# A change to a kernel

A Trainium2 kernel in raw Bass. Each change is traced through the code before it is run; then its result is given, and at the end why.

## The inputs

From the reference program:

~~~python
D_MODEL = 1024
BATCH = 1
SEQ = 512
DEPTH = 1
CHUNK = 64
D_MIX = D_MODEL
GM_GROUPS = 8
GM_GROUP_DIM = 64
GM_WIDTH = GM_GROUPS * GM_GROUP_DIM
GM_BLOCK = 128
DN_HEADS = 4
DN_HEAD_DIM = 128
DN_WIDTH = DN_HEADS * DN_HEAD_DIM
DN_CONV = 4
D_IN = 2 * GM_WIDTH + 4 * DN_WIDTH + 2 * DN_HEADS
D_FF = 2816
EPS = 1e-6
N_META = 16
BLOCK = 128
PAD = BLOCK - N_META
HEAD_DIM = 64
SB_HEADS = 8
SB_WIDTH = SB_HEADS * HEAD_DIM
SWA_Q_HEADS = 16
SWA_KV_HEADS = 2
SWA_GROUP = SWA_Q_HEADS // SWA_KV_HEADS
SWA_WIDTH = SWA_Q_HEADS * HEAD_DIM
SWA_KV_WIDTH = SWA_KV_HEADS * HEAD_DIM
WINDOW = 128
ROPE_THETA = 10000.0
RMS_EPS = 1e-6
SPLITS = (SB_WIDTH, SB_WIDTH, SB_WIDTH, SWA_WIDTH, SWA_KV_WIDTH, SWA_KV_WIDTH, SB_WIDTH, SWA_WIDTH, D_MODEL, D_MODEL)
IN_COLS = sum(SPLITS)
_drawn_inputs = setup_inputs
def setup_inputs(seed=0):
    out = dict(first_inputs(seed))
    for name, value in second_inputs(seed + 1).items():
        if name != "x":
            out[name + "_2"] = value
    return out
def setup_inputs(seed=0):
    import zlib
    import numpy as np
    out = dict(_drawn_inputs(seed))
    spreads = {}
    factors = {'gm_ln_g': 3.445,
     'gm_ln_b': 8.0,
     'dn_norm': 3.304,
     'ffn2_norm': 3.352,
     'norm_gain_2': 8.0,
     'attn_sinks_2': 8.0,
     'final_norm_gain_2': 2.702}
    for name, (base, spread) in spreads.items():
        noise = np.random.default_rng([zlib.crc32(name.encode()), seed]).standard_normal(out[name].shape)
        drawn = base * np.exp(spread * noise) if base else spread * noise
        out[name] = __import__('jax').numpy.asarray(drawn.astype(out[name].dtype))
    for name, factor in factors.items():
        out[name] = (out[name] * factor).astype(out[name].dtype)
    return out
~~~

## The kernel

This version passes the check below. Parts that the changes do not touch are left out, as marked.

~~~python
from contextlib import ExitStack
import numpy as np
import concourse.bass as bass
from concourse import mybir
P = 128
F32 = mybir.dt.float32
F32R = mybir.dt.float32r
ALU = mybir.AluOpType
ACT = mybir.ActivationFunctionType
AX_X = mybir.AxisListType.X
T = 512
D = 1024
KD = D // P
TT = T // P
FF = 2816
FP = FF // (2 * P)
SLAB = 2048
SC = SLAB // KD
META = 16
TM = META + T
CH = 64
# ... lines 22 to 24 left out
GG = 8
HD = 64
NEG = -1e30
V_FFN1, V_MIX, V_FFN2, V_FIN1, V_N2, V_DN, V_CONV = 0, 8, 16, 24, 32, 40, 41
ROWS = V_CONV + 48
V_FG2 = ROWS
# ... lines 31 to 35 left out
N_P2 = N_FFN2 + 3 * FP
# ... lines 37 to 40 left out
def constants():
# ... lines 42 to 44 left out
    ones = np.ones((P, P))
    base = [np.eye(P), ones, np.full((P, 8), 1e-6)]
# ... lines 47 to 52 left out
    half = HD // 2
# ... lines 54 to 70 left out
def program(nc, a, out):
    with ExitStack() as ctx:
        sem = lambda name: ctx.enter_context(nc.semaphore(name))
# ... lines 74 to 78 left out
        raw = sb("raw", [P, 2, SLAB])
        w_hi = sb("w_hi", [P, 2, SLAB], F32R)
        w_lo = sb("w_lo", [P, 2, SLAB], F32R)
        xT = sb("xT", [P, KD, T])
        xn_hi = sb("xn_hi", [P, KD, TM], F32R)
        xn_lo = sb("xn_lo", [P, KD, TM], F32R)
        base_c = sb("base_c", [P, 2 * P + 8])
        ident, ones, epsc = base_c[:, 0:P], base_c[:, P:2 * P], base_c[:, 2 * P:2 * P + 1]
        rows_at = cursor[0]
        rows = sb("rows", [P, P])
        cols = sb("cols", [P, P])
# ... lines 90 to 93 left out
        rtok = sb("rtok", [P, TT])
        sq = sb("sq", [P, 2, T])
        smalls_at = cursor[0]
        sumsq = sb("sumsq", [P, TM])
        gs = sb("gs", [P, 2, T])
# ... lines 99 to 110 left out
        meta_f = sb("meta_f", [P, KD, META])
# ... lines 112 to 118 left out
        qkv = sb("qkv", [P, 12, T])
# ... lines 120 to 141 left out
        S = sb("S", [P, 2, T])
# ... lines 143 to 145 left out
        wsT = sb("wsT", [P, GG, P])
# ... lines 147 to 175 left out
        Qs = sb("Qs", [P, 4, T])
        Ks = sb("Ks", [P, 4, TM])
# ... lines 178 to 183 left out
        Vw = sb("Vw", [P, TT, P])
# ... lines 185 to 193 left out
        kraw = sb("kraw", [P, TM])
# ... lines 195 to 216 left out
        banks = [ctx.enter_context(nc.psum_tensor(f"bank{i}", [P, 512], F32)) for i in range(8)]
        def quarters(ap):
            return ap.rearrange("p (a b) -> p a b", a=4)
        def over4(ap):
            return ap.unsqueeze(1).to_broadcast([P, 4, P])
# ... lines 222 to 228 stand in the diff
        xT_mm, x_ready, cols_ready = sem("xT_mm"), sem("x_ready"), sem("cols_ready")
        sq_done, acc_done, stat_mm, ln_done, rstd_done = (
            sem(s) for s in ("sq_done", "acc_done", "stat_mm", "ln_done", "rstd_done"))
        xhi_done, xlo_done, gain_done = sem("xhi_done"), sem("xlo_done"), sem("gain_done")
        rt_mm, rt_done, r4_st, r4_ln, f_done = sem("rt_mm"), sem("rt_done"), sem("r4_st"), sem("r4_ln"), sem("f_done")
        meta_act, meta_dve, meta_mm, meta_loaded = sem("meta_act"), sem("meta_dve"), sem("meta_mm"), sem("meta_loaded")
        out_done = sem("out_done")
        f_gate, f_up, f_silu, f_mul, f_hi, f_lo = (sem(s) for s in ("f_gate", "f_up", "f_silu", "f_mul", "f_hi", "f_lo"))
        mix_in, lnc_in = sem("mix_in"), sem("lnc_in")
        rw_done, conv_step, conv_done, qkv_done = sem("rw_done"), sem("conv_step"), sem("conv_done"), sem("qkv_done")
        ba_split, ba_mm, act_sm, dve_sm, cum_mm = sem("ba_split"), sem("ba_mm"), sem("act_sm"), sem("dve_sm"), sem("cum_mm")
        ws_mm, ws_done = sem("ws_mm"), sem("ws_done")
        l2sq, l2mm, l2rn, l2n, va_done = sem("l2sq"), sem("l2mm"), sem("l2rn"), sem("l2n"), sem("va_done")
# ... lines 242 to 252 left out
        ob_done, ob_sq, ob_mm, ob_rn, ob_nrm, yb_done, y_hi, y_lo = (
            sem(s) for s in ("ob_done", "ob_sq", "ob_mm", "ob_rn", "ob_nrm", "yb_done", "y_hi", "y_lo"))
        att_in, kr_mm, kr_st, kr_done, rot_mm, rp_st, rope_done = (
            sem(s) for s in ("att_in", "kr_mm", "kr_st", "kr_done", "rot_mm", "rp_st", "rope_done"))
        zm_mm, am_st, gm_st, z_mm, a_st, d_st, g_done, w_done, x_mm, e_done, pv_mm = (
            sem(s) for s in ("zm_mm", "am_st", "gm_st", "z_mm", "a_st", "d_st", "g_done", "w_done", "x_mm", "e_done", "pv_mm"))
        tm_done, wm_done, xm_mm, em_done, pvm_mm, o1_done, f2_ev = (
            sem(s) for s in ("tm_done", "wm_done", "xm_mm", "em_done", "pvm_mm", "o1_done", "f2_ev"))
        zsilu, bz_done = sem("zsilu"), sem("bz_done")
        z2_mm, s_st, s2_done, p2_done, n_st, pn_done, x2_mm, e2_done, pv2_mm, o2_done = (
# ... lines 263 to 268 stand in the diff
            return banks[(4 if s < 2 else 0) + t][:, SC * (s % 2):SC * (s % 2) + SC]
        def gain(q, d):
            at = (V_FFN1, V_MIX, V_FFN2, V_FG2)[q] + d
            return cols[:, at:at + 1]
        qT = lambda h: qkv[:, h]
# ... lines 274 to 279 stand in the diff
        def _(sp):
            def load(n, src, slot=None):
                slot = n % 2 if slot is None else slot
                if not isinstance(n, int) or n >= 2:
                    sp.wait_ge(split_done, n - 1)
                sp.dma_start(raw[:, slot, :].rearrange("p (k c) -> p k c", k=src.shape[1]), src).then_inc(slab_loaded[slot], 16)
            def ffn(n0, wg, wu, wd):
# ... lines 287 to 296 left out
                with sp.Fori(0, FP // 2) as j:
                    load(n1 + 2 * j, d[:, bass.ds(j * 4, 2), :], n1 % 2)
                    load(n1 + 2 * j + 1, d[:, bass.ds(j * 4 + 2, 2), :], (n1 + 1) % 2)
                load(n1 + FP - 1, d[:, 2 * FP - 2:2 * FP, :])
            def columns(n0, w, slabs):
                v = w.rearrange("(k p) c -> p k c", p=P)
                for i, s in enumerate(slabs):
# ... lines 304 to 313 stand in the diff
            sp.dma_start(mixm[:].rearrange("p a b -> p (a b)"), a["c_mix"]).then_inc(mix_in, 16)
            with nc.allow_non_contiguous_dma(reason="eight columns of a row"):
                sp.dma_start(wba[:], a["w_in"][0].rearrange("(k p) c -> p k c", p=P)[:, :, 3072:3080]).then_inc(mix_in, 16)
            sp.dma_start(wsraw[:], a["gm_w_s"][0].rearrange("g i j -> i g j")).then_inc(mix_in, 16)
            bsv = a["gm_b_s"][0].rearrange("(m two) i -> two m i", two=2)
            for half in range(2):
                sp.dma_start(bs[64 * half:64 * half + 64], bsv[half].partition_broadcast(64)).then_inc(mix_in, 16)
            columns(N_MIX + 2, a["w_in"][0], MIX_SLABS[2:7])
            sp.wait_ge(conv_done, 12)
            sp.dma_start(lnc[:, 0, :], a["gm_ln_g"][0].partition_broadcast(P)).then_inc(lnc_in, 16)
# ... lines 324 to 390 left out
        def _(act):
# ... lines 392 to 410 left out
            def ffn(base):
                def pair(i, guard):
                    for f in range(2):
                        act.wait_ge(f_gate, base + 2 * i + f + 1)
                        A(gs[:, f], gs[:, f], ACT.Silu).then_inc(f_silu, 1)
                    for f in range(2):
                        act.wait_ge(f_mul, base + 2 * i + f + 1)
# ... lines 418 to 426 stand in the diff
            act.dma_start(meta_in[:], a["meta_tokens_2"]).then_inc(meta_loaded, 16)
            act.dma_start(hvec[:, 0, :], a["dn_dt_bias"][0].partition_broadcast(P)).then_inc(hvec_in, 16)
            act.dma_start(hvec[:, 1, :], a["dn_a_log"][0].partition_broadcast(P)).then_inc(hvec_in, 16)
            act.dma_start(sinks[:], a["attn_sinks_2"][0].partition_broadcast(P)).then_inc(hvec_in, 16)
# ... lines 431 to 439 stand in the diff
            act.wait_ge(meta_loaded, 16)
            A(meta_sq[:], meta_in[:], ACT.Square, accum_out=tiny[0:META, 0:1]).then_inc(meta_act, 1)
            act.wait_ge(meta_act, 1)
# ... lines 443 to 450 stand in the diff
            act.wait_ge(mix_in, 80)
# ... lines 452 to 458 stand in the diff
                    act.wait_ge(ba_mm, 2)
                    A(hp(s_e), ba[:, 0:4], ACT.Exp, scale=-1.0).then_inc(act_sm, 1)
                    act.wait_ge(dve_sm, 2)
                    A(s_t, s_a, ACT.Abs).then_inc(act_sm, 1)
                    act.wait_ge(act_sm, 2)
                    A(s_t, s_t, ACT.Exp, scale=-1.0).then_inc(act_sm, 1)
                    act.wait_ge(act_sm, 3)
                    A(s_t, s_t, ACT.Ln, bias=1.0).then_inc(act_sm, 1)
                    A(s_ea[:, 0:4], hvec[:, 1], ACT.Exp).then_inc(act_sm, 1)
                    act.wait_ge(dve_sm, 7)
                    A(s_eg, s_c[:, 0], ACT.Exp).then_inc(act_sm, 1)
# ... lines 470 to 494 stand in the diff
                    A(vtok[:, t, (b // 2) * SC:(b // 2 + 1) * SC], banks[(6, 7, 0, 1)[b]][:, (t % 2) * SC:(t % 2 + 1) * SC],
                      ACT.Gelu_apprx_tanh, scale=rtok[:, t:t + 1]).then_inc(va_done, 1)
            act.preload_act_table_set("natural_log_exp_and_others")
            for h in range(H):
# ... lines 499 to 502 left out
                else:
                    act.wait_ge(l2n, 8)
# ... lines 505 to 509 left out
                for part, bias in ((0, s_ngc), (1, s_c[:, 0])):
                    act.wait_ge(arg_done, 2 * h + part + 1)
                    for p in range(4):
                        e = (sq, hf)[h % 2][:, part, p * P:(p + 1) * P]
                        A(e, e, ACT.Exp,
                          bias=bias[:, 4 * h + p:4 * h + p + 1]).then_inc(exp_done, 1)
# ... lines 516 to 566 left out
            A(gs[:, 1], gs[:, 1], ACT.Ln, bias=epsc, scale=1.0 / D).then_inc(r4_ln, 1)
            act.wait_ge(r4_ln, 1)
            A(gs[:, 1], gs[:, 1], ACT.Exp, scale=-0.5).then_inc(r4_ln, 1)
            act.wait_ge(rt_done, 2)
            for s in range(2):
                for t in range(TT):
                    if t % 2 == 0:
# ... lines 574 to 582 stand in the diff
                act.wait_ge(zm_mm, half + 1)
                A(sq[:, 0, 256 * half:256 * half + 256], banks[2 + half][:, 0:256], ACT.Abs).then_inc(am_st, 1)
            act.wait_ge(am_st, 2)
            A(sq[:, 0], sq[:, 0], ACT.Exp, scale=-1.0).then_inc(am_st, 1)
            act.wait_ge(am_st, 3)
            A(sq[:, 0], sq[:, 0], ACT.Ln, bias=1.0).then_inc(am_st, 1)
# ... lines 589 to 686 left out
        def _(dve):
# ... lines 688 to 712 left out
            def token_factor(n):
                dve.wait_ge(rt_mm, n)
                V.tensor_copy(rtok[:], banks[7][:, 0:TT]).then_inc(rt_done, 1)
            def ffn(base, n0, q):
                def pair(i, guard):
# ... lines 718 to 722 left out
                    for f in range(2):
# ... lines 724 to 727 left out
                        dve.wait_ge(f_silu, base + 2 * i + f + 1)
                        dve.wait_ge(f_up, base + 2 * i + f + 1)
                        V.tensor_tensor(hf[:, f], hf[:, f], gs[:, f], ALU.mult).then_inc(f_mul, 1)
                    for f in range(2):
                        dve.wait_ge(f_mul, base + 2 * i + f + 1)
                        dve.wait_ge(f_hi, base + 2 * i + f + 1)
                        at = bass.ds(2 * i + f, 1) if guard else slice(f, f + 1)
                        V.tensor_tensor(h_lo[:, at, :].rearrange("p a t -> p (a t)"), hf[:, f],
# ... lines 736 to 741 stand in the diff
                    if d < KD:
                        dve.wait_ge(eighths, 8 * (n0 + 3 * FP - 1) + d + 1)
                        V.scalar_tensor_tensor(out=xT[:, d], in0=banks[(d + 4) % 8][:], scalar=0.5, in1=xT[:, d],
# ... lines 745 to 754 stand in the diff
                    V.tensor_copy(xT[:, d], banks[d][:]).then_inc(x_ready, 1)
# ... lines 756 to 774 stand in the diff
            V.tensor_tensor(wba_lo[:, 0:KD * 8], wba[:].rearrange("p k c -> p (k c)"), wba_hi[:, 0:KD * 8].bitcast(F32), ALU.subtract).then_inc(ba_split, 1)
# ... lines 776 to 787 stand in the diff
                    dve.wait_ge(conv_done, j - 1)
                V.tensor_tensor(rw[:, j % 2, 3:3 + T], banks[j % 4][:], rstd[:], ALU.mult).then_inc(rw_done, 1)
                dve.wait_ge(rw_done, j + 1)
                if j >= 2:
                    dve.wait_ge(qkv_done, j - 1)
                acc = hf[:, j % 2]
                tap = lambda i: cols[:, V_CONV + 12 * i + j:V_CONV + 12 * i + j + 1]
                dve.wait_ge(conv_step, 3 * j + 1)
                V.tensor_scalar(acc, rw[:, j % 2, 0:T], tap(0), None, ALU.mult).then_inc(conv_step, 1)
                for i in range(1, 4):
# ... lines 798 to 807 stand in the diff
                    dve.wait_ge(ba_mm, 2)
                    dve.wait_ge(act_sm, 1)
                    V.tensor_tensor(hp(s_a), ba[:, 4:8], head4(hvec[:, 0]), ALU.add).then_inc(dve_sm, 1)
                    V.tensor_scalar(s_e, s_e, 1.0, None, ALU.add).then_inc(dve_sm, 1)
                    dve.wait_ge(dve_sm, 3)
                    V.reciprocal(s_beta, s_e).then_inc(dve_sm, 1)
                    dve.wait_ge(act_sm, 5)
                    V.scalar_tensor_tensor(out=s_t, in0=s_a, scalar=0.0, in1=s_t, op0=ALU.max, op1=ALU.add).then_inc(dve_sm, 1)
                    dve.wait_ge(dve_sm, 5)
                    V.scalar_tensor_tensor(out=hp(s_g), in0=hp(s_t), scalar=-1.0, in1=head4(s_ea[:, 0:4]), op0=ALU.mult, op1=ALU.mult).then_inc(dve_sm, 1)
                    dve.wait_ge(cum_mm, 1)
                    V.tensor_copy(s_c.rearrange("p a b -> p (a b)"), banks[5][:, 0:64]).then_inc(dve_sm, 1)
                    dve.wait_ge(dve_sm, 7)
                    V.tensor_scalar(s_ngc, s_c[:, 0], -1.0, None, ALU.mult).then_inc(dve_sm, 1)
# ... lines 822 to 831 stand in the diff
                at = slice(4 * h, 4 * h + 4)
                e = (sq, hf)[h % 2]
                dve.wait_ge(kt_mm, h + 1)
# ... lines 835 to 943 left out
            V.tensor_tensor(gs[:, 1], banks[5][:], rstd[:], ALU.mult).then_inc(r4_st, 1)
            dve.wait_ge(r4_st, 1)
            V.tensor_tensor(gs[:, 1], gs[:, 1], rstd[:], ALU.mult).then_inc(r4_st, 1)
            V.memset(factor[:, 0:META], 1.0).then_inc(f_done, 1)
            dve.wait_ge(r4_ln, 2)
            V.tensor_tensor(factor_t, rstd[:], gs[:, 1], ALU.mult).then_inc(f_done, 1)
            dve.wait_ge(f_done, 2)
            for j in range(4):
                dve.wait_ge(eighths, 8 * N_P2 + 4 * j + 4)
# ... lines 953 to 961 stand in the diff
                        V.scalar_tensor_tensor(out=xT[:, d], in0=xT[:, d], scalar=cols[:, V_FIN1 + d:V_FIN1 + d + 1], in1=rstd[:],
                                               op0=ALU.mult, op1=ALU.mult).then_inc(x_ready, 1)
                    dve.wait_ge(att_in, 32)
                for half in range(2):
                    hc = slice(264 * half, 264 * half + 264)
                    V.tensor_tensor(dst[:, hc], banks[2 * (j % 2) + half][:, 0:264], factor[:, hc], ALU.mult).then_inc(pq_ev, 1)
            def rope_k(g):
# ... lines 969 to 976 left out
                for half in range(2):
                    hc = slice(264 * half, 264 * half + 264)
                    dve.wait_ge(kr_st, 4 * g + 2 * half + 2)
                    V.tensor_tensor(Kw[:, g, hc], Kw[:, g, hc], hf[:, half, 0:264], ALU.add).then_inc(kr_done, 1)
            def q_ev(j):
                dve.wait_ge(eighths, 8 * (N_P2 + 7) + 4 * j + 4)
# ... lines 983 to 988 stand in the diff
            for j in range(8):
# ... lines 990 to 996 stand in the diff
                    dve.wait_ge(rope_done, j - 1)
                V.tensor_tensor(hf[:, j % 2], banks[(6, 4)[j % 2]][:], sinT[:, META:], ALU.mult).then_inc(rp_st, 1)
                V.tensor_tensor(Qw[:, j], gs[:, j % 2], cosT[:, META:], ALU.mult).then_inc(rp_st, 1)
# ... lines 1000 to 1003 left out
            def gate_ev(t):
                dve.wait_ge(eighths, 8 * (N_P2 + 11) + 4 * t + 4)
# ... lines 1006 to 1136 left out
        def _(pe):
            mm1 = nc.tensor.matmul
            def three(bank, hi, lo, rhi, rlo, start, stop):
                mm1(bank, hi, rhi, start=start, stop=False)
                mm1(bank, hi, rlo, start=False, stop=False)
                return mm1(bank, lo, rhi, start=False, stop=stop)
            def feature_steps(n, f, k0, k1, bank):
                slot = n % 2
                if k0 == 0 and f == 0:
                    pe.wait_ge(split_done, n + 1)
                for k in range(k0, k1):
                    c = k * SC + f * P
                    ins = three(bank[:], w_hi[:, slot, c:c + P], w_lo[:, slot, c:c + P], xn_hi[:, k, META:TM], xn_lo[:, k, META:TM], k == 0, k == KD - 1)
                    if k % 2:
                        ins.then_inc(eighths, 1)
            def stat(q):
                pe.wait_ge(acc_done, 8 * q + 8 if q < 3 else 40)
                ins = mm1(banks[4][:], ones, sums, start=True, stop=True)
                if q == 3:
                    ins = mm1(banks[5][:], ones, sums2, start=True, stop=True)
                ins.then_inc(stat_mm, 1)
            def token_factor(from_):
# ... lines 1159 to 1179 stand in the diff
                                pe.wait_ge(freed, base + 2 * i + f - 1)
                            for k in range(KD):
                                c = k * SC + f * P
                                ins = three(banks[2 * part + f][:], w_hi[:, slot, c:c + P], w_lo[:, slot, c:c + P],
# ... lines 1184 to 1191 stand in the diff
                with pe.Fori(1, FP) as i:
                    pair(i, False)
                n1 = n0 + 2 * FP
                def down(m, slot, first, last):
                    pe.wait_ge(split_done, n1 + m + 1)
                    pe.wait_ge(f_lo, base + 2 * m + 2)
                    for d in range(KD):
                        if first and d == 4:
                            pe.wait_ge(f_gate, base + 2 * FP)
# ... lines 1201 to 1214 left out
            pe.wait_ge(consts, 16)
            def turn(t, d, done):
                ins = nc.tensor.transpose(banks[d][:, t * P:(t + 1) * P], xload[:, t, d * P:(d + 1) * P], ident)
                if done:
                    ins.then_inc(xT_mm, 1)
            for t in range(TT - 1):
# ... lines 1221 to 1228 stand in the diff
            pe.wait_ge(cols_ready, 1)
# ... lines 1230 to 1255 stand in the diff
                        ins = nc.tensor.transpose(banks[6 + g // 4][:, (g % 4) * P:(g % 4 + 1) * P], wsraw[:, g], ident)
                    ins.then_inc(ws_mm, 1)
                if j == 3:
                    pe.wait_ge(ba_split, 4)
                    for k in range(KD):
                        c = slice(8 * k, 8 * k + P)
                        ins = three(banks[4][:], wba_hi[:, c], wba_lo[:, c], xn_hi[:, k, META:TM], xn_lo[:, k, META:TM], k == 0, k == KD - 1)
# ... lines 1263 to 1273 left out
            def token_tile(n, t, bank, c0):
                c = slice(META + t * P, META + (t + 1) * P)
                for k in range(KD):
                    w = slice(k * SC, (k + 1) * SC)
                    o = bank[:, c0:c0 + SC]
                    mm1(o, xn_hi[:, k, c], w_hi[:, n % 2, w], start=k == 0, stop=False)
                    mm1(o, xn_hi[:, k, c], w_lo[:, n % 2, w], start=False, stop=False)
                    ins = mm1(o, xn_lo[:, k, c], w_hi[:, n % 2, w], start=False, stop=k == KD - 1)
# ... lines 1282 to 1293 stand in the diff
                    pe.wait_ge(ws_done, 2) if j == 0 else pe.wait_ge(rw_done, 12)
                token_tile(n, t, banks[(6, 7, 0, 1)[j // 2]], SC * (j % 2))
            pe.wait_ge(l2n, 8)
            pe.wait_ge(va_done, 4)
# ... lines 1298 to 1417 left out
            for h in range(H):
# ... lines 1419 to 1425 left out
                mm1(banks[4 + h % 2][:], ones, sq[:, h % 2], start=True, stop=True).then_inc(ob_mm, 1)
            for m in range(4):
                out_steps(m, 4, KD)
            for m in range(4, KD):
                if m % 2 == 0:
                    pe.wait_ge(split_done, N_OUT1 + m // 2 + 1)
                pe.wait_ge(x_ready, 16 + m - 3)
# ... lines 1433 to 1441 stand in the diff
            pe.wait_ge(f_done, 2)
            token_factor(factor_t)
            def key_tile(n, f, b):
                for half in range(2):
                    hc = slice(264 * half, 264 * half + 264)
                    for k in range(KD):
                        c = k * SC + f * P
                        ins = three(banks[b + half][:, 0:264], w_hi[:, n % 2, c:c + P], w_lo[:, n % 2, c:c + P], xn_hi[:, k, hc], xn_lo[:, k, hc], k == 0, k == KD - 1)
                        if half and k % 2:
                            ins.then_inc(eighths, 1)
            def value_tile(n, t, o, f0, width, incs):
                c = slice(0, P) if t is None else slice(META + t * P, META + (t + 1) * P)
                for k in range(KD):
                    w = slice(k * SC + f0, k * SC + f0 + width)
                    mm1(o, xn_hi[:, k, c], w_hi[:, n % 2, w], start=k == 0, stop=False)
                    mm1(o, xn_hi[:, k, c], w_lo[:, n % 2, w], start=False, stop=False)
                    ins = mm1(o, xn_lo[:, k, c], w_hi[:, n % 2, w], start=False, stop=k == KD - 1)
                    if incs and (k + 1) % (KD // incs) == 0:
                        ins.then_inc(eighths, 1)
# ... lines 1461 to 1466 left out
            for s in range(2):
                n = N_P2 + 4 + s
                pe.wait_ge(split_done, n + 1)
                if s:
                    pe.wait_ge(pt_ev, 5)
                value_tile(n, None, banks[6][:, 0:SC], 0, SC, 0)
                for t in range(TT):
                    value_tile(n, t, banks[4 + t // 2][:, SC * (t % 2):SC * (t % 2) + SC], 0, SC, 2)
            n = N_P2 + 6
            pe.wait_ge(split_done, n + 1)
# ... lines 1477 to 1503 stand in the diff
                if j == 1:
                    pe.wait_ge(kr_done, 2)
                    rotate_k(1)
            rotate_q(7)
            gate_at = [0]
            def gate_steps(count):
                for i in range(gate_at[0], gate_at[0] + count):
                    t, k = i // KD, i % KD
                    if k == 0:
                        if t >= 2:
                            pe.wait_ge(f2_ev, t - 1)
                        else:
                            pe.wait_ge(rope_done, 8)
# ... lines 1517 to 1529 stand in the diff
                    h, t = u // 4, u % 4
                    r, j, n = slice(HD * (h % 2), HD * (h % 2) + HD), h // 2, (t + 1) * P
# ... lines 1532 to 1538 stand in the diff
                if 0 <= u < 32:
                    h, t = u // 4, u % 4
                    pe.wait_ge(w_done, u + 1)
                    if u >= 2:
                        pe.wait_ge(e_done, u - 1)
                    for b in range(t + 1):
                        ins = nc.tensor.transpose(banks[2 + u % 2][:, b * P:(b + 1) * P], w3(u)[:, b * P:(b + 1) * P], ident)
# ... lines 1546 to 1689 left out
~~~

## The check

Each version is built for the chip and then run in the instruction-level simulator with its race detector on. The run must end, and the outputs must be finite and agree with the reference within bounds. A version can fail by a data race, a semaphore race, a deadlock, NaN or inf, wrong values, a read of memory that it has not written, or a refusal by the build. The simulator fills memory that was never written with NaN and refuses most reads of bytes that still belong to an earlier tile. The race detector takes semaphore waits and drains, with what follows from them, as order. Queue order serves between TensorE's matmuls and transposes, except in the row-tile case below; on another engine it does not order a compute instruction's write after an earlier compute instruction's read, whatever the distance. It also counts as data races, when nothing orders them, two engines on one PSUM bank and 32-partition quadrant, reads included; two matmuls from different row tiles of one tiling mode into one bank and quadrant; and two Pool instructions in which different Q7 cores both read or both write the same 16 partitions, the cores being counted from each operand's start partition. A wait on an engine's compute instruction covers its earlier compute instructions. Most reads of SBUF or PSUM bytes last written under another tensor's name are refused, padding included.

## Change 1, to the kernel above

~~~diff
--- before.py
+++ after.py
@@ -222,7 +222,7 @@
         def per_block(ap):
             return ap.unsqueeze(2).to_broadcast([P, 4, P])
         x_loaded = [sem(f"x_loaded{t}") for t in range(TT)]
-        consts, hvec_in, rows_in = sem("consts"), sem("hvec_in"), sem("rows_in")
+        consts, hvec_in, rows_in, row0_in = sem("consts"), sem("hvec_in"), sem("rows_in"), sem("row0_in")
         slab_loaded = [sem("slab_loaded0"), sem("slab_loaded1")]
         hi_done, split_done = sem("hi_done"), sem("split_done")
         eighths = sem("eighths")
@@ -263,6 +263,7 @@
             sem(s) for s in ("z2_mm", "s_st", "s2_done", "p2_done", "n_st", "pn_done", "x2_mm", "e2_done", "pv2_mm", "o2_done"))
         a_hi, a_lo, sb_ev, sw_st, mg_done, mghi_done, mglo_done = (
             sem(s) for s in ("a_hi", "a_lo", "sb_ev", "sw_st", "mg_done", "mghi_done", "mglo_done"))
+        vw_mm = sem("vw_mm")
         pq_ev, pt_ev, th_done = sem("pq_ev"), sem("pt_ev"), sem("th_done")
         fsq_done, fsum_done, fln_done, ost_v = sem("fsq_done"), sem("fsum_done"), sem("fln_done"), sem("ost_v")
         def out_bank(s, t):
@@ -274,6 +275,7 @@
         kT = lambda h: qkv[:, 4 + h]
         vT = lambda h: qkv[:, 8 + h]
         atT, Lm = kT, vT
+        vwf = gs[:].rearrange("p a b -> p (a b)")[:, 0:TM]
         w3 = lambda u: (gs[:, 0], gs[:, 1], hf[:, 0])[u % 3]
         block = ctx.enter_context(nc.Block())
         @block.sync
@@ -304,10 +306,11 @@
                     load(n0 + i, v[:, :, s * SC:(s + 1) * SC])
             xv = a["x"].rearrange("b (t p) d -> (b p) t d", p=P)
             wg1 = a["ffn1_w_gate"][0].rearrange("(k p) f -> p k f", p=P)
+            load(0, wg1[:, :, 0:SC])
+            sp.dma_start(rows[V_FFN1:V_FFN1 + 8, :], a["ffn1_norm"].rearrange("b (k p) -> (b k) p", p=P)).then_inc(row0_in, 16)
             sp.dma_start(base_c[:], a["c_base"]).then_inc(consts, 16)
             for t in range(TT):
                 sp.dma_start(xload[:, t, :], xv[:, t, :]).then_inc(x_loaded[t], 16)
-            load(0, wg1[:, :, 0:SC])
             ffn(N_FFN1, a["ffn1_w_gate"][0], a["ffn1_w_up"][0], a["ffn1_w_down"][0])
             columns(N_MIX, a["w_in"][0], MIX_SLABS[0:2])
             sp.wait_ge(eighths, 8 * N_MIX)
@@ -418,9 +421,15 @@
                         dst = h_hi[:, bass.ds(2 * i + f, 1), :] if guard else h_hi[:, f:f + 1, :]
                         nc.scalar.copy(dst.rearrange("p a t -> p (a t)"), hf[:, f]).then_inc(f_hi, 1)
                 pair(0, False)
+                if base == 0:
+                    act.wait_ge(meta_dve, 2)
+                    nc.scalar.copy(xn_hi[:, :, 0:META], meta_f[:]).then_inc(meta_act, 1)
                 with act.Fori(1, FP) as i:
                     pair(i, True)
-            for name, r, n in (("ffn1_norm", V_FFN1, 8), ("mix_norm", V_MIX, 8), ("ffn2_norm", V_FFN2, 8), ("norm_gain_2", V_N2, 8), ("dn_norm", V_DN, 1)):
+            act.preload_act_table_set("natural_log_exp_and_others")
+            act.wait_ge(slab_loaded[0], 16)
+            nc.scalar.copy(w_hi[:, 0], raw[:, 0]).then_inc(hi_done, 1)
+            for name, r, n in (("mix_norm", V_MIX, 8), ("ffn2_norm", V_FFN2, 8), ("norm_gain_2", V_N2, 8), ("dn_norm", V_DN, 1)):
                 act.dma_start(rows[r:r + n, :], a[name].rearrange("b (k p) -> (b k) p", p=P)).then_inc(rows_in, 16)
             act.dma_start(rows[V_FIN1:V_FIN1 + 8, :], a["final_norm"].rearrange("(k p) -> k p", p=P)).then_inc(rows_in, 16)
             act.dma_start(rows[V_CONV:V_CONV + 48, :], a["dn_conv_w"][0].rearrange("j (c p) -> (j c) p", p=P)).then_inc(rows_in, 16)
@@ -431,9 +440,6 @@
             act.wait_ge(cols_ready, 1)
             for d in range(KD):
                 high(0, d)
-                if d == 3:
-                    act.wait_ge(slab_loaded[0], 16)
-                    nc.scalar.copy(w_hi[:, 0], raw[:, 0]).then_inc(hi_done, 1)
             for d in range(KD):
                 square(0, d)
             root(0)
@@ -443,8 +449,6 @@
             A(tiny[0:META, 1:2], tiny[0:META, 0:1], ACT.Ln, bias=epsc[0:META], scale=1.0 / D).then_inc(meta_act, 1)
             act.wait_ge(meta_act, 2)
             A(tiny[0:META, 2:3], tiny[0:META, 1:2], ACT.Exp, scale=-0.5).then_inc(meta_act, 1)
-            act.wait_ge(meta_dve, 2)
-            nc.scalar.copy(xn_hi[:, :, 0:META], meta_f[:]).then_inc(meta_act, 1)
             act.wait_ge(hvec_in, 48)
             ffn(0)
             norm(1)
@@ -452,7 +456,7 @@
             nc.scalar.copy(wba_hi[:, 0:KD * 8], wba[:].rearrange("p k c -> p (k c)")).then_inc(ba_split, 1)
             act.preload_act_table(ACT.Silu)
             for j in range(12):
-                if j == 7:
+                if j == 8:
                     act.preload_act_table_set("natural_log_exp_and_others")
                     hp = lambda ap: ap.rearrange("p (h t) -> p h t", h=4)
                     ba = banks[5][:, 0:32].rearrange("p (t c) -> p c t", c=8)
@@ -470,25 +474,24 @@
                     act.wait_ge(dve_sm, 9)
                     A(s_kd, s_kd, ACT.Exp).then_inc(act_sm, 1)
                     A(egl[:], s_c[:, 2:4], ACT.Exp).then_inc(act_sm, 1)
+                    def l2_root(i):
+                        act.wait_ge(l2mm, i + 1)
+                        if i >= 2:
+                            act.wait_ge(l2n, i - 1)
+                        A(gs[:, i % 2], banks[4 + i % 2][:], ACT.Ln, bias=epsc).then_inc(l2rn, 1)
+                        act.wait_ge(l2rn, 2 * i + 1)
+                        A(gs[:, i % 2], gs[:, i % 2], ACT.Exp, scale=-0.5).then_inc(l2rn, 1)
+                    for i in range(9):
+                        if i < 8:
+                            act.wait_ge(qkv_done, i + 1)
+                            if i >= 2:
+                                act.wait_ge(l2mm, i - 1)
+                            A(sq[:, i % 2], qkv[:, i], ACT.Square).then_inc(l2sq, 1)
+                        if i:
+                            l2_root(i - 1)
                     act.preload_act_table(ACT.Silu)
                 act.wait_ge(conv_done, j + 1)
                 A(qkv[:, j], hf[:, j % 2], ACT.Silu).then_inc(qkv_done, 1)
-            act.preload_act_table_set("natural_log_exp_and_others")
-            def l2_root(j):
-                act.wait_ge(l2mm, j + 1)
-                if j >= 2:
-                    act.wait_ge(l2n, j - 1)
-                A(gs[:, j % 2], banks[4 + j % 2][:], ACT.Ln, bias=epsc).then_inc(l2rn, 1)
-                act.wait_ge(l2rn, 2 * j + 1)
-                A(gs[:, j % 2], gs[:, j % 2], ACT.Exp, scale=-0.5).then_inc(l2rn, 1)
-            for j in range(9):
-                if j < 8:
-                    act.wait_ge(qkv_done, j + 1)
-                    if j >= 2:
-                        act.wait_ge(l2mm, j - 1)
-                    A(sq[:, j % 2], qkv[:, j], ACT.Square).then_inc(l2sq, 1)
-                if j:
-                    l2_root(j - 1)
             for b in range(4):
                 act.wait_ge(eighths, 8 * (N_MIX + 6) + 4 * b + 4)
                 for t in range(2 * (b % 2), 2 * (b % 2) + 2):
@@ -574,9 +577,8 @@
                         act.wait_ge(eighths, 8 * (N_P2 + 4 + s) + 2 * t + 4)
                     nc.scalar.mul(Vs[:, t, s * SC:(s + 1) * SC], banks[4 + t // 2][:, SC * (t % 2):SC * (t % 2) + SC], rtok[:, t:t + 1]).then_inc(pt_ev, 1)
                 nc.scalar.copy(Vm[:, s * SC:(s + 1) * SC], banks[6][0:META, 0:SC]).then_inc(pt_ev, 1)
-            act.wait_ge(eighths, 8 * (N_P2 + 6) + 8)
-            for t in range(TT):
-                nc.scalar.mul(Vw[:, t], banks[4][:, t * P:(t + 1) * P], rtok[:, t:t + 1]).then_inc(pt_ev, 1)
+            act.wait_ge(vw_mm, 2)
+            nc.scalar.copy(Vw[:].rearrange("p a b -> p (a b)"), banks[4][:]).then_inc(pt_ev, 1)
             nc.scalar.copy(Vwm[:], banks[6][0:META, 0:P]).then_inc(pt_ev, 1)
             act.preload_act_table_set("natural_log_exp_and_others")
             for half in range(2):
@@ -736,6 +738,8 @@
                                         h_hi[:, at, :].bitcast(F32).rearrange("p a t -> p (a t)"), ALU.subtract).then_inc(f_lo, 1)
                 dve.wait_ge(rstd_done, q + 1)
                 pair(0, False)
+                if q == 0:
+                    meta_split()
                 with dve.Fori(1, FP) as i:
                     pair(i, True)
                 for d in range(KD + 1):
@@ -745,10 +749,11 @@
                                                op0=ALU.mult, op1=ALU.add).then_inc(x_ready, 1)
                     if d:
                         norm_step(q + 1, d - 1)
+            dve.wait_ge(hi_done, 1)
+            V.tensor_tensor(w_lo[:, 0], raw[:, 0], w_hi[:, 0].bitcast(F32), ALU.subtract).then_inc(split_done, 1)
             dve.wait_ge(xT_mm, 1)
-            V.tensor_copy(cols[:, 0:ROWS], banks[7][:, 0:ROWS]).then_inc(cols_ready, 1)
+            V.tensor_copy(cols[:, 0:KD], banks[7][:, 0:KD]).then_inc(cols_ready, 1)
             dve.wait_ge(cols_ready, 1)
-            V.tensor_tensor(cols[:, V_FG2:V_FG2 + KD], cols[:, V_FIN1:V_FIN1 + KD], cols[:, V_N2:V_N2 + KD], ALU.mult).then_inc(cols_ready, 1)
             for d in range(KD + 1):
                 if d < KD:
                     dve.wait_ge(xT_mm, d + 2)
@@ -756,19 +761,20 @@
                 if d:
                     dve.wait_ge(x_ready, d)
                     low(0, d - 1)
-                if d == 4:
-                    dve.wait_ge(hi_done, 1)
-                    V.tensor_tensor(w_lo[:, 0], raw[:, 0], w_hi[:, 0].bitcast(F32), ALU.subtract).then_inc(split_done, 1)
             for d in range(KD):
                 add_square(0, d)
             dve.wait_ge(meta_act, 3)
             V.tensor_scalar(meta_in[:], meta_in[:], tiny[0:META, 2:3], None, ALU.mult).then_inc(meta_dve, 1)
-            dve.wait_ge(meta_mm, 1)
-            V.tensor_tensor(meta_f[:], banks[5][:, 0:KD * META].rearrange("p (k m) -> p k m", k=KD),
-                            cols[:, V_N2:V_N2 + KD].unsqueeze(2).to_broadcast([P, KD, META]), ALU.mult).then_inc(meta_dve, 1)
-            dve.wait_ge(meta_act, 4)
-            dve.wait_ge(meta_dve, 2)
-            V.tensor_tensor(xn_lo[:, :, 0:META], meta_f[:], xn_hi[:, :, 0:META].bitcast(F32), ALU.subtract).then_inc(meta_dve, 1)
+            def meta_split():
+                dve.wait_ge(meta_mm, 1)
+                V.tensor_copy(cols[:, KD:ROWS], banks[6][:, KD:ROWS]).then_inc(cols_ready, 1)
+                dve.wait_ge(cols_ready, 2)
+                V.tensor_tensor(cols[:, V_FG2:V_FG2 + KD], cols[:, V_FIN1:V_FIN1 + KD], cols[:, V_N2:V_N2 + KD], ALU.mult).then_inc(cols_ready, 1)
+                V.tensor_tensor(meta_f[:], banks[5][:, 0:KD * META].rearrange("p (k m) -> p k m", k=KD),
+                                cols[:, V_N2:V_N2 + KD].unsqueeze(2).to_broadcast([P, KD, META]), ALU.mult).then_inc(meta_dve, 1)
+                dve.wait_ge(meta_act, 4)
+                dve.wait_ge(meta_dve, 2)
+                V.tensor_tensor(xn_lo[:, :, 0:META], meta_f[:], xn_hi[:, :, 0:META].bitcast(F32), ALU.subtract).then_inc(meta_dve, 1)
             ffn(0, N_FFN1, 0)
             dve.wait_ge(mix_in, 80)
             dve.wait_ge(ba_split, 1)
@@ -776,12 +782,6 @@
             for w in (wba_hi, wba_lo):
                 V.memset(w[:, KD * 8:wba_w].bitcast(F32), 0.0).then_inc(ba_split, 1)
             V.memset(rw[:, :, 0:3], 0.0).then_inc(conv_step, 1)
-            token_factor(1)
-            dve.wait_ge(ws_mm, 1)
-            for half in range(2):
-                V.tensor_copy(wsT[:, 4 * half:4 * half + 4].rearrange("p g i -> p (g i)"), banks[6 + half][:]).then_inc(ws_done, 1)
-            dve.wait_ge(ws_done, 2)
-            V.memset(wsT[CH:P, :, 0:CH], 0.0).then_inc(ws_done, 1)
             for j in range(12):
                 dve.wait_ge(eighths, 8 * N_MIX + 4 * j + 4)
                 if j >= 2:
@@ -798,10 +798,18 @@
                     dve.wait_ge(conv_step, 3 * j + i + 1)
                     V.scalar_tensor_tensor(out=acc, in0=rw[:, j % 2, i:i + T], scalar=tap(i), in1=acc, op0=ALU.mult, op1=ALU.add)\
                         .then_inc(conv_done if i == 3 else conv_step, 1)
+                if j == 3:
+                    token_factor(1)
+                if j == 5:
+                    dve.wait_ge(ws_mm, 1)
+                    for half in range(2):
+                        V.tensor_copy(wsT[:, 4 * half:4 * half + 4].rearrange("p g i -> p (g i)"), banks[6 + half][:]).then_inc(ws_done, 1)
+                    dve.wait_ge(ws_done, 2)
+                    V.memset(wsT[CH:P, :, 0:CH], 0.0).then_inc(ws_done, 1)
                 if j == 4:
                     dve.wait_ge(ba_mm, 1)
                     V.tensor_tensor(baf[:], banks[4][0:8, :], rstd[0:8, :], ALU.mult).then_inc(dve_sm, 1)
-                if j == 6:
+                if j == 7:
                     hp = lambda ap: ap.rearrange("p (h t) -> p h t", h=4)
                     head4 = lambda ap: ap.unsqueeze(2).to_broadcast([P, 4, 4])
                     ba = banks[5][:, 0:32].rearrange("p (t c) -> p c t", c=8)
@@ -822,10 +830,11 @@
                     V.tensor_tensor(s_kd, s_c[:, 1], s_c[:, 0], ALU.subtract).then_inc(dve_sm, 1)
                     dve.wait_ge(act_sm, 6)
                     V.tensor_tensor(s_be, s_beta, s_eg, ALU.mult).then_inc(dve_sm, 1)
-            for j in range(8):
-                dve.wait_ge(l2rn, 2 * j + 2)
-                V.scalar_tensor_tensor(out=qkv[:, j], in0=qkv[:, j], scalar=P ** -0.5 if j < 4 else 1.0, in1=gs[:, j % 2],
-                                       op0=ALU.mult, op1=ALU.mult).then_inc(l2n, 1)
+                if j == 9:
+                    for i in range(8):
+                        dve.wait_ge(l2rn, 2 * i + 2)
+                        V.scalar_tensor_tensor(out=qkv[:, i], in0=qkv[:, i], scalar=P ** -0.5 if i < 4 else 1.0, in1=gs[:, i % 2],
+                                               op0=ALU.mult, op1=ALU.mult).then_inc(l2n, 1)
             dve.wait_ge(act_sm, 8)
             dve.wait_ge(dve_sm, 10)
             for h in range(H):
@@ -953,9 +962,9 @@
                 V.scalar_tensor_tensor(out=Qs[:, j], in0=banks[j][:], scalar=0.125, in1=factor_t, op0=ALU.mult, op1=ALU.mult).then_inc(pq_ev, 1)
                 if j == 0:
                     token_factor(2)
-            for j in range(5):
-                dst = Ks[:, j] if j < 4 else kraw[:]
-                dve.wait_ge(eighths, 8 * (N_P2 + 2) + 4 * j + 4 if j < 4 else 8 * (N_P2 + 6) + 4)
+            for j in range(6):
+                dst = Ks[:, j] if j < 4 else kraw[:] if j == 4 else vwf
+                dve.wait_ge(eighths, 8 * (N_P2 + 2) + 4 * j + 4 if j < 4 else 8 * (N_P2 + 6) + 4 * (j - 4) + 4)
                 if j == 4:
                     dve.wait_ge(sq_done, 40)
                     for d in range(KD):
@@ -983,6 +992,8 @@
                 if j >= 2:
                     dve.wait_ge(rot_mm, j - 1)
                     dve.wait_ge(rp_st, 2 * (j - 1))
+                else:
+                    dve.wait_ge(vw_mm, 2)
                 V.scalar_tensor_tensor(out=gs[:, j % 2], in0=banks[j % 2][:], scalar=0.125, in1=factor_t, op0=ALU.mult, op1=ALU.mult).then_inc(pq_ev, 1)
             rope_k(0)
             q_ev(0)
@@ -990,7 +1001,7 @@
                 if j < 7:
                     q_ev(j + 1)
                 dve.wait_ge(rot_mm, j + 1)
-                dve.wait_ge(pq_ev, 14 + j + 1)
+                dve.wait_ge(pq_ev, 16 + j + 1)
                 if j < 2:
                     dve.wait_ge(kr_done, 2 + 2 * j)
                 else:
@@ -1159,21 +1170,27 @@
                 for t in range(TT):
                     ins = mm1(banks[7][:, t:t + 1], from_[:, t * P:(t + 1) * P], ident[:, 0:1], start=True, stop=True)
                 ins.then_inc(rt_mm, 1)
-            def first_tile(q, n):
+            def first_tiles(q, n):
                 pe.wait_ge(split_done, n + 1)
-                pe.wait_ge(x_ready, 8 * q + 5)
+                pe.wait_ge(x_ready, 8 * q + 6)
                 for k in range(KD):
                     pe.wait_ge(xlo_done, 8 * q + k + 1)
-                    feature_steps(n, 0, k, k + 1, banks[0])
+                    for f in range(2):
+                        c = k * SC + f * P
+                        ins = three(banks[f][:], w_hi[:, n % 2, c:c + P], w_lo[:, n % 2, c:c + P], xn_hi[:, k, META:TM], xn_lo[:, k, META:TM],
+                                    k == 0, k == KD - 1)
+                        if k == KD - 1:
+                            ins.then_inc(eighths, 4)
+                stat(q)
             def ffn(base, n0, q):
                 def pair(i, first):
                     for part, freed in ((0, f_gate), (1, f_up)):
                         slot = (n0 + part) % 2
                         pe.wait_ge(split_done, n0 + 2 * i + part + 1)
+                        if first and part == 0:
+                            first_tiles(q, n0)
+                            continue
                         for f in range(2):
-                            if first and part == 0 and f == 0:
-                                first_tile(q, n0)
-                                continue
                             if first:
                                 pe.wait_ge(x_ready, 8 * q + 5 + 2 * part + f)
                             else:
@@ -1184,8 +1201,6 @@
                                             xn_hi[:, k, META:TM], xn_lo[:, k, META:TM], k == 0, k == KD - 1)
                                 if k % 2:
                                     ins.then_inc(eighths, 1)
-                            if first and part == 0:
-                                stat(q)
                 pair(0, True)
                 if q == 0:
                     meta_turn()
@@ -1221,8 +1236,8 @@
                 pe.wait_ge(x_loaded[t], 16)
                 for d in range(KD - 1):
                     turn(t, d, False)
-            pe.wait_ge(rows_in, 112)
-            nc.tensor.transpose(banks[7][:, 0:ROWS], rows[0:ROWS, :], ident[0:ROWS, 0:ROWS]).then_inc(xT_mm, 1)
+            pe.wait_ge(row0_in, 16)
+            nc.tensor.transpose(banks[7][:, 0:KD], rows[0:KD, :], ident[0:KD, 0:KD]).then_inc(xT_mm, 1)
             pe.wait_ge(x_loaded[TT - 1], 16)
             for d in range(KD - 1):
                 turn(TT - 1, d, True)
@@ -1230,26 +1245,41 @@
             for t in range(TT):
                 turn(t, KD - 1, t == TT - 1)
             def meta_turn():
+                pe.wait_ge(rows_in, 96)
+                nc.tensor.transpose(banks[6][:, 0:ROWS], rows[0:ROWS, :], ident[0:ROWS, 0:ROWS])
                 pe.wait_ge(meta_dve, 1)
                 for d in range(KD):
                     ins = nc.tensor.transpose(banks[5][:, d * META:(d + 1) * META], meta_in[:, d * P:(d + 1) * P], ident[0:META, 0:META])
                 ins.then_inc(meta_mm, 1)
             ffn(0, N_FFN1, 0)
+            def lengths(i0):
+                for i in range(i0, min(i0 + 2, 8)):
+                    pe.wait_ge(l2sq, i + 1)
+                    if i < 2:
+                        pe.wait_ge(dve_sm, 7)
+                    else:
+                        pe.wait_ge(l2rn, 2 * i - 3)
+                    mm1(banks[4 + i % 2][:], ones, sq[:, i % 2], start=True, stop=True).then_inc(l2mm, 1)
             for j in range(12):
                 n, f = N_MIX + j // 2, j % 2
-                if j == 0:
-                    first_tile(1, n)
-                    stat(1)
+                if j < 2:
+                    if j == 0:
+                        first_tiles(1, n)
                     continue
                 if j >= 4:
                     pe.wait_ge(rw_done, j - 3)
                 else:
                     pe.wait_ge(x_ready, 8 + 5 + j)
-                feature_steps(n, f, 0, KD, banks[j % 4])
-                if j == 1:
+                feature_steps(n, f, 0, 4, banks[j % 4])
+                if j >= 10:
+                    lengths(4 * j - 38)
+                feature_steps(n, f, 4, KD, banks[j % 4])
+                if j >= 9:
+                    lengths(4 * j - 36)
+                if j == 3:
                     pe.wait_ge(rstd_done, 2)
                     token_factor(rstd)
-                if j == 2:
+                if j == 4:
                     pe.wait_ge(mix_in, 80)
                     pe.wait_ge(rt_done, 1)
                     for g in range(GG):
@@ -1282,12 +1312,6 @@
                     if k % 4 == 3:
                         ins.then_inc(eighths, 1)
             for j in range(8):
-                pe.wait_ge(l2sq, j + 1)
-                if j < 2:
-                    pe.wait_ge(dve_sm, 7)
-                else:
-                    pe.wait_ge(l2rn, 2 * j - 3)
-                mm1(banks[4 + j % 2][:], ones, sq[:, j % 2], start=True, stop=True).then_inc(l2mm, 1)
                 n, t = N_MIX + 6 + j // 4, j % 4
                 if t == 0:
                     pe.wait_ge(split_done, n + 1)
@@ -1433,9 +1457,9 @@
                 out_steps(m, 0, KD)
             ffn(2 * FP, N_FFN2, 2)
             for j in range(4):
-                if j == 0:
-                    first_tile(3, N_P2)
-                    stat(3)
+                if j < 2:
+                    if j == 0:
+                        first_tiles(3, N_P2)
                     continue
                 pe.wait_ge(x_ready, 24 + 5 + j)
                 feature_steps(N_P2 + j // 2, j % 2, 0, KD, banks[j])
@@ -1477,27 +1501,32 @@
             pe.wait_ge(pq_ev, 10)
             key_tile(n, 0, 0)
             pe.wait_ge(pt_ev, 10)
-            value_tile(n, None, banks[6][:, 0:P], P, P, 0)
-            for t in range(TT):
-                value_tile(n, t, banks[4][:, t * P:(t + 1) * P], P, P, 1)
+            pe.wait_ge(pq_ev, 12)
+            key_tile(n, 1, 2)
+            def turn_values():
+                nc.tensor.transpose(banks[6][0:META, 0:P], vwf[:, 0:META], ident).then_inc(vw_mm, 1)
+                for t in range(TT):
+                    ins = nc.tensor.transpose(banks[4][:, t * P:(t + 1) * P], vwf[:, META + t * P:META + (t + 1) * P], ident)
+                ins.then_inc(vw_mm, 1)
             def rotate_k(g):
                 for w, bb in ((dup_k[g], (2, 3)), (rot_k[g], (5, 7))):
                     for half in range(2):
                         ins = mm1(banks[bb[half]][:, 0:264], w, kraw[:, 264 * half:264 * half + 264], start=True, stop=True)
                 ins.then_inc(kr_mm, 1)
             def rotate_q(j):
-                pe.wait_ge(pq_ev, 14 + j + 1)
+                pe.wait_ge(pq_ev, 16 + j + 1)
                 if j >= 2:
                     pe.wait_ge(rope_done, j - 1)
                 else:
-                    pe.wait_ge(pt_ev, 15)
+                    pe.wait_ge(pt_ev, 12)
                 mm1(banks[(6, 4)[j % 2]][:], rot_q, gs[:, j % 2], start=True, stop=True).then_inc(rot_mm, 1)
-            pe.wait_ge(pq_ev, 14)
+            pe.wait_ge(pq_ev, 16)
             pe.wait_ge(att_in, 32)
             rotate_k(0)
+            turn_values()
             for j in range(8):
                 if j >= 2:
-                    pe.wait_ge(pq_ev, 14 + j - 1)
+                    pe.wait_ge(pq_ev, 16 + j - 1)
                 feature_steps(N_P2 + 7 + j // 2, j % 2, 0, KD, banks[j % 2])
                 if j:
                     rotate_q(j - 1)
@@ -1517,13 +1546,13 @@
                     feature_steps(N_P2 + 11 + t // 2, t % 2, k, k + 1, banks[6 + t % 2])
                 gate_at[0] += count
             pe.wait_ge(kr_done, 4)
-            for half in range(2):
-                r = slice(HD * half, HD * half + HD)
-                for j in range(4):
-                    for t in range(TT):
-                        c = (4 * j + t) * META
-                        ins = mm1(banks[2 + half][:, c:c + META], Qs[r, j, t * P:(t + 1) * P], Ks[r, j, 0:META], start=True, stop=True)
-                ins.then_inc(zm_mm, 1)
+            for i in range(4 * TT):
+                j, t, c = i // TT, i % TT, i * META
+                for half in range(2):
+                    r = slice(HD * half, HD * half + HD)
+                    ins = mm1(banks[2 + half][:, c:c + META], Qs[r, j, t * P:(t + 1) * P], Ks[r, j, 0:META], start=True, stop=True)
+                    if i == 4 * TT - 1:
+                        ins.then_inc(zm_mm, 1)
             for step in range(32 + 3):
                 u = step
                 if u < 32:
@@ -1532,7 +1561,7 @@
                     if u >= 2:
                         pe.wait_ge(g_done, u - 1)
                     else:
-                        pe.wait_ge(pq_ev, 22)
+                        pe.wait_ge(pq_ev, 24)
                     mm1(banks[u % 2][:, 0:n], Qs[r, j, t * P:(t + 1) * P], Ks[r, j, META:META + n], start=True, stop=True).then_inc(z_mm, 1)
                     gate_steps(1)
                 u = step - 2
~~~

### Trace

1. The hunks in order.
- New semaphores `row0_in` and `vw_mm`; `vwf` is a 528-column view of `gs`.
- SP: slab 0 is loaded first, and ffn1_norm goes to rows 0..7 on `row0_in`.
- ACT `ffn`: the meta copy moves after `pair(0)`. The `w_hi` copy of slab 0 moves to the top. Six row DMAs remain on `rows_in`.
- ACT mixer: the smalls block moves from j=7 to j=8 and takes in the whole l2 loop.
- ACT phase 2: Vw becomes one copy of bank 4 behind `vw_mm`.
- DVE: `meta_split` after pair 0; `w_lo` split at the top; cols copied in two parts; token factor at j=3, wsT at j=5, smalls at j=7, l2n at j=9.
- DVE phase 2: the key loop has six trips, `q_ev` waits on `vw_mm`, and `pq_ev` constants rise by 2.
- PE: `first_tiles` fills banks 0 and 1; rows turn in bank 6; `lengths` sits inside the j loop; values are computed feature-major in banks 2, 3 and transposed; the zm matmuls are interleaved.

2. Startup. Could the early split touch a live buffer? ACT waits `slab_loaded[0]` 16, copies, and gives hi_done 1. DVE waits on that and gives split_done 1. `load(2)` waits split_done 1, so raw slot 0 is safe. The old code already wrote `w_hi[:, 0]` while the last x transposes could be pending, so an overlap with `xload` was not being relied on.

3. Rows. Four names plus final_norm and conv make 6 DMAs, 96 in all, matching `rows_in, 96`. Rows 0..7 are covered by `row0_in` 16, which PE met earlier. The first transpose fills bank 7 columns 0..7. DVE copies them, and PE waits cols_ready 1 before it turns x into bank 7.

4. Bank 6 in `meta_turn`. Is its x data read by then? Part 1, f=1 of pair 0 waits x_ready 5+2+1=8, which covers bank 6. DVE waits meta_mm 1, given after the rows transpose. Bank 6 is next written by `down` at d=2. PE got there through later pairs whose `freed` waits need DVE work past `meta_split`. Columns 8..88 are written before gain 1 is wanted, and the x_ready increments of the next norm follow them on DVE.

5. Meta cycle. DVE pair 0, then meta_mm, then meta_dve 2, then a wait on meta_act 4. ACT finishes pair 0 from DVE's f_mul, waits meta_dve 2, and gives meta_act 4. PE gives meta_mm after its pair 0 without needing DVE's split. The chain is acyclic. `xn_hi[:, :, 0:META]` is disjoint from the columns PE reads then. What aliases `rows` or `meta_in` is left out.

6. `first_tiles`. Each f gives 4 at k=7, so eighths go 8n to +4 to +8. DVE's waits at +4 and +8 match banks 0 and 1. x_ready 8q+6 covers d=4 and d=5, whose old data sat in banks 0 and 1. `stat` writes bank 4, freed by x_ready 8q+1; acc_done needs only DVE and ACT norm work.

7. Mixer j loop, early trips. After j=3 PE waits rstd_done 2, then the factor goes to bank 7 (d=3, x_ready 12; PE has waited 16). The ba matmul writes bank 4 after that same rstd wait. DVE answers rt_done at j=3, PE waits for it at j=4, and DVE waits ws_mm at j=5. At j=4 PE needs rw_done 1 only. This ordering closes.

8. Smalls at DVE j=7. DVE waits act_sm 1. ACT reaches its j=8 block with conv_done 8, given before DVE's block. PE needs rw_done at most 8 at j=11, and DVE has given 8. The PE lines that give ba_mm 2 and cum_mm are left out. They must lie after the j=7 features if they wait on dve_sm 6, and before `lengths(0)` at j=9; the printed lines do not contradict that.

9. l2 by hand. ACT squares 0 and 1 (qkv_done is 8 already). PE at j=9 runs features, then lengths(0): l2sq 1 and 2, dve_sm 7. ACT root 0 gives l2rn 2; sq 2 needs l2mm 1; root 1 gives l2rn 4; sq 3 needs l2mm 2. Root 2 needs l2mm 3 and l2n 1. DVE at j=9 needs eighths of j=9 and qkv_done 8, both available, then gives l2n 1. PE j=10 mid: lengths(2) waits l2sq 3, 4 and l2rn 1, 3. End of j=10: lengths(4) waits l2rn 5 and 7. Middle of j=11: lengths(6) waits l2sq 8 and l2rn 11. The last call starts at 8 and is empty. All eight l2mm arrive, and no cycle appears: DVE waits only on l2rn, and PE's remaining features need rw_done 7 and 8.

10. Hazards there. Banks 4 and 5 are free of features (j%4). Bank 5's cum data is copied under dve_sm 7, and baf's read of bank 4 precedes it. `gs` was last read by DVE in the ffn, ordered by conv_done. `sq` slot reuse waits l2mm i-1. DVE's in-place qkv write waits l2rn 2i+2, after the square. Conv's hf slots for j=8 and 9 need qkv_done 7 and 8 only.

11. Phase 2 values. pq_ev runs Q 4, K 8, kraw 2, vwf 2: 16. `key_tile(n, 1, 2)` waits 12, which is j=3's read of banks 2, 3. DVE j=5 reads banks 2+half at eighths +8. Each half of `vwf` is multiplied by `factor`, 1.0 on the meta columns, matching the old rtok scaling and the unscaled Vwm. Is `gs` free? DVE waited f_done 2, which covers its read of `gs[:, 1]`; `gs[:, 0]` was ordered by rstd_done 4.

12. Transposes. [128,16] gives [16,128] in bank 6, and four [128,128] go to bank 4. Both banks are free by pt_ev 10. `rotate_k` needs pq_ev 16, so banks 2, 3 are read. ACT waits vw_mm 2, then pt_ev reaches 12, the value `rotate_q` waits for. `q_ev` 0 and 1 overwrite `gs` only after vw_mm 2. `turn_values` precedes the feature tiles and waits on nothing from q_ev, so no deadlock. Final pq_ev is 16+8=24, matching. A left-out wait on pt_ev 15 cannot be seen.

13. zm interleave. Alternating row tiles go to banks 2 and 3, never one bank. The Trainium skill's TensorE page says matmuls complete in program order, so zm_mm 1 comes from half 0's last and 2 from half 1's. Each half's wait covers its sixteen blocks.

14. Weighing. No fault follows from the printed lines. The riskiest new access is the `vwf` reuse of `gs`, closed by `dve.wait_ge(vw_mm, 2)` and the f_done wait; the remaining risk is the left-out cum_mm placement and buffer aliases. The forecast is a pass.

Verdict before the run: it passes the check (chance of passing: 82 in 100).

### Result

The version passed the check.

## Why change 1 passed

A near version failed with a data race:

~~~text
PsumBankConflict: PSUM bank conflict (core 0): PE WRITE(bank2) and the earlier DVE READ(bank2) both use PSUM bank 2, partitions 0-31, and nothing orders them: the earlier instruction is DVE instruction #570 and engine PE is only synchronized with DVE instructions through #569.
Prior Instruction I-2994 : DVE TensorTensor wait:S[eighths]>=688 out=[dt.float32@Ks_107_set+1584:[[2112, 128], [1, 264]]] in=[dt.float32@bank2_set:[[512, 128], [1, 264]], dt.float32@sumsq_64_set:[[528, 128], [1, 264]]] op=AluOpType.mult  update:S[pq_ev]++1
[cut]
~~~

From that version to this one:

~~~diff
--- before.py
+++ after.py
@@ -1502,4 +1502,5 @@
             key_tile(n, 0, 0)
             pe.wait_ge(pt_ev, 10)
+            pe.wait_ge(pq_ev, 12)
             key_tile(n, 1, 2)
             def turn_values():
~~~

The tightest place is the new `key_tile(n, 1, 2)`, which computes the windowed values feature-major into banks 2 and 3. DVE's key loop last read those banks at j=3, through `banks[2 * (j % 2) + half]`. The `pq_ev` count is 4 after Qs, 10 after Ks j=2 and 12 after Ks j=3. The earlier `pe.wait_ge(pq_ev, 10)` therefore covers only j=2, whose banks 0 and 1 `key_tile(n, 0, 0)` reuses. `pe.wait_ge(pt_ev, 10)` counts ACT's value copies and does not order DVE's j=3 read of bank 2.

The only differing line is `pe.wait_ge(pq_ev, 12)`. Without it the checker names a PE write of bank 2 against the DVE read that writes Ks at offset 1584 = 3 * 528, so j=3, half 0. PE is synchronized only through DVE #569, one short of #570; this fits `pq_ev` 10. With the line, both halves of j=3 are finished first.

The deciding rule is in the stated check and the message: two engines on one PSUM bank and quadrant need an order. The Trainium skill's PSUM page agrees and describes a hardware collision error. In the kernel before the change, the values went to banks 4 and 6 after `pt_ev` 10. There, banks 2 and 3 were next written in `rotate_k`, after `pe.wait_ge(pq_ev, 14)`. Chip behaviour: not run.

The trace in hindsight. The forecast was right. Step 11 decided it: "`key_tile(n, 1, 2)` waits 12, which is j=3's read of banks 2, 3". Step 14 ranked the `vwf` reuse of `gs` higher, but the near run broke at the banks.

Step 6 is false for q=0 in "bank 4, freed by x_ready 8q+1". There `V.tensor_copy(xT[:, d], banks[d][:])` frees bank 4 at x_ready 5; the wait for 6 in `first_tiles` covers it. The same step's "d=4 and d=5, whose old data sat in banks 0 and 1" is false for q=0 too: there banks 0 and 1 held d=0 and d=1, freed at x_ready 1 and 2, which the wait for 6 also covers. For q of 1 and 3, which follow the `down` tiles read through `banks[(d + 4) % 8]`, both statements hold. For q=2 the lines that would show the banks are left out.

Step 8 rested on left-out lines for `ba_mm` and `cum_mm`. Step 12 left a possible old `pt_ev` 15 wait open, and step 5 the aliases of `rows` and `meta_in`. The pass settles these for the simulator.

To carry over. When a matmul group moves to other PSUM banks, find the last reader of each new bank and count its semaphore to that reader's final increment; a wait that covered the old banks may stop two increments short.
